# A change to a kernel

A Trainium2 kernel in raw Bass. Each change is traced through the code before it is run; then its result is given, and at the end why.

## The inputs

From the reference program:

~~~python
D_MODEL = 1024
BATCH = 1
SEQ = 512
DEPTH = 1
DEC_BATCH = 8
DEC_SEQ = 4
PAST_LEN = 4096
PAGE_SIZE = 128
D_MIX = D_MODEL
D_CONV = D_MIX // 2
CONV_GROUPS = 8
CONV_W = 3
D_MLSTM = D_MIX - D_CONV
MLSTM_HEADS = 4
MLSTM_DH = D_MLSTM // MLSTM_HEADS
MLSTM_CHUNK = 64
D_IN = 3 * D_CONV + 4 * D_MLSTM + 2 * MLSTM_HEADS
PEER_HEADS = 8
PEER_NKEYS = 128
PEER_NEXP = PEER_NKEYS * PEER_NKEYS
PEER_DKEY = 256
PEER_DHALF = PEER_DKEY // 2
PEER_TOPK = 16
PEER_BLOCK = 256
EPS = 1e-6
kernel_name = "hybrid_conv_mlstm_peer_adaln_step"
_drawn_inputs = setup_inputs
def setup_inputs(seed: int = 0) -> dict:
    key = jax.random.key(seed)
    ks = jax.random.split(key, 32)
    nrm = jax.random.normal
    f32 = jnp.float32
    D = D_MODEL
    return {
        "x_prompt": nrm(ks[0], (BATCH, SEQ, D), f32),
        "x_sample": nrm(ks[1], (DEC_BATCH, DEC_SEQ, D), f32),
        "c_prompt": nrm(ks[2], (BATCH, D), f32),
        "c_sample": nrm(ks[3], (DEC_BATCH, D), f32),
        "state_conv": 0.5 * nrm(ks[4], (DEPTH, DEC_BATCH, CONV_W - 1, D_CONV), f32),
        "state_mlstm_C": 0.1 * nrm(ks[5], (DEPTH, DEC_BATCH, MLSTM_HEADS, MLSTM_DH, MLSTM_DH), f32),
        "state_mlstm_n": 0.1 * nrm(ks[6], (DEPTH, DEC_BATCH, MLSTM_HEADS, MLSTM_DH), f32),
        "state_mlstm_m": 0.5 * nrm(ks[7], (DEPTH, DEC_BATCH, MLSTM_HEADS), f32),
        "w_mod": 0.5 * D ** -0.5 * nrm(ks[8], (DEPTH, D, 6 * D), f32),
        "b_mod": 0.02 * nrm(ks[9], (DEPTH, 6 * D), f32),
        "g_mix": 1.0 + 0.02 * nrm(ks[10], (DEPTH, D), f32),
        "w_in": D ** -0.5 * nrm(ks[11], (DEPTH, D, D_IN), f32),
        "w_conv": CONV_W ** -0.5 * nrm(ks[12], (DEPTH, CONV_W, D_CONV), f32),
        "b_i": 0.1 * nrm(ks[13], (DEPTH, MLSTM_HEADS), f32),
        "b_f": jnp.linspace(3.0, 6.0, MLSTM_HEADS, dtype=f32)[None, :] + 0.1 * nrm(ks[14], (DEPTH, MLSTM_HEADS), f32),
        "g_conv": 1.0 + 0.02 * nrm(ks[15], (DEPTH, D_CONV), f32),
        "g_mlstm": 1.0 + 0.02 * nrm(ks[16], (DEPTH, D_MLSTM), f32),
        "w_out": D_MIX ** -0.5 * nrm(ks[17], (DEPTH, D_MIX, D), f32),
        "g_ffn": 1.0 + 0.02 * nrm(ks[18], (DEPTH, D), f32),
        "w_pq": D ** -0.5 * nrm(ks[19], (DEPTH, D, PEER_HEADS * PEER_DKEY), f32),
        "sub_keys": PEER_DHALF ** -0.5 * nrm(ks[20], (DEPTH, 2, PEER_HEADS, PEER_NKEYS, PEER_DHALF), f32),
        "u_tab": D ** -0.5 * nrm(ks[21], (DEPTH, PEER_NEXP, D), f32),
        "v_tab": nrm(ks[22], (DEPTH, PEER_NEXP, D), f32),
        "g_final": 1.0 + 0.02 * nrm(ks[23], (D,), f32),
    }
def setup_inputs(seed=0):
    import zlib
    import numpy as np
    out = dict(_drawn_inputs(seed))
    spreads = {}
    factors = {'g_conv': 50.509, 'g_mlstm': 50.652, 'g_final': 25.113, 'g_ffn': 14.475}
    for name, (base, spread) in spreads.items():
        noise = np.random.default_rng([zlib.crc32(name.encode()), seed]).standard_normal(out[name].shape)
        drawn = base * np.exp(spread * noise) if base else spread * noise
        out[name] = __import__('jax').numpy.asarray(drawn.astype(out[name].dtype))
    for name, factor in factors.items():
        out[name] = (out[name] * factor).astype(out[name].dtype)
    return out
~~~

## The kernel

This version passes the check below. Parts that the changes do not touch are left out, as marked.

~~~python
from contextlib import ExitStack
import concourse.bass as bass
from concourse import mybir
F32 = mybir.dt.float32
F32R = mybir.dt.float32r
BF16 = mybir.dt.bfloat16
U32 = mybir.dt.uint32
ALU = mybir.AluOpType
ACT = mybir.ActivationFunctionType
AXX = mybir.AxisListType.X
P = 128
D = 1024
KT = D // P
TP = 512
NB, NL = 8, 4
TS = NB * NL
T = TP + TS
HF = T // 2
NH = 4
DH = 128
DC = 512
CT = DC // P
NSEQ = 1 + NB
PH, PK = 8, 16
NKEY = 128
HP = 2 * PH
MODS = [4, 5, 6, 7, 0, 1, 2, 3] + list(range(8, 24))
NMA, NMS, NMOD = 8, 20, 24
PAIR_AFTER = {n: NMA + i for i, n in enumerate((1, 2, 3, 5, 6, 7, 9, 10, 11, 13, 14, 15))}
NQ, NC, NOUT, NPQ = 16, 12, KT, HP
U_CONV = 1 + NQ
U_OUT = U_CONV + NC
U_PQ = U_OUT + NOUT
NU = U_PQ + NPQ
RAW = 6
TABS = 4
GR = 32 + NH
LOWEST = -3.0e38
BIG = 1.0e30
EPS = 1e-6
VEC = {}
# ... lines 42 to 46 left out
NVEC = _at
EOFF = [0, 512, 896, 1152]
EW = 1280
NCH = NKEY
GRP = 8
NT = 2 * NCH
TD = T - P - TS
STILES = [TD, 0, 128, 256]
NST = len(STILES)
RAGGED = 16 + 15 * 8
TB = 32
NTB = TD // TB
STEP_TOK = TB // 4
NSTEP = TD // STEP_TOK
SPL = 4
UG = 6
PB = P * TS // P
NDOT = P + PB
NIT = 2 * NDOT
L2_DOTS = [0, 11, 22, 32, 46]
N_SHUF = 50
G_FIRST, G_SPAN = 51, 62
N_SWAP = 39
N_GELU = NCH + 2
GATE_BANKS = (4, 5, 7)
N_DIRECT = NCH - GRP
N_KEPT = N_DIRECT - GRP
GROUPS = [15, 14] + list(range(14))
N_FOLD = NCH + 40
AFTER_T, AFTER_S, AFTER_D, AFTER_ST = ([17, 21, 24, 27], [18, 22, 25, 28], [19, None, None, None], [20, 23, 26, None])
def weight_stream():
    order = [("mod", m, u) for m in range(NMA) for u in range(2)] + [("unit", 0, 0)]
    for n in range(1, U_CONV):
        order.append(("unit", n, 0))
        if n in PAIR_AFTER:
            order += [("mod", PAIR_AFTER[n], 0), ("mod", PAIR_AFTER[n], 1)]
    order += [("unit", n, 0) for n in range(U_CONV, U_PQ + 1)]
    order += [("mod", m, u) for m in range(NMS, NMOD) for u in range(2)]
    return order + [("unit", n, 0) for n in range(U_PQ + 1, NU)]
STREAM = weight_stream()
AT_MOD = {(i, u): p for p, (kind, i, u) in enumerate(STREAM) if kind == "mod"}
AT_UNIT = {i: p for p, (kind, i, u) in enumerate(STREAM) if kind == "unit"}
SQUARES_AT = {124: (0, 1), 125: (2, 3), 126: (4,)}
N_LASTGATE = G_FIRST + (NSTEP - 1) * G_SPAN // NSTEP
N_YT = NCH + 121
S_YX = 122
def gate_steps(n):
    return [st for st in range(NSTEP) if G_FIRST + st * G_SPAN // NSTEP == n]
def sparse_until(n):
    if n < NCH:
        return min(NDOT, L2_DOTS[-1] + 2 * NSTEP + 2 * (n - G_FIRST - G_SPAN))
    return NDOT + max(0, min(NDOT, (n - N_GELU) * 10 // 7))
def item_time(q):
    early = L2_DOTS[-1]
    if q < PB:
        return 7 + q
    if q < early:
        return N_SWAP + (q - PB) * 9 // (early - PB)
    if q < early + 2 * NSTEP:
        return G_FIRST + (q - early) // 2 * G_SPAN // NSTEP
    if q < NDOT:
        return G_FIRST + G_SPAN + (q - early - 2 * NSTEP) // 2
    return N_GELU + (q - NDOT) * 7 // 10
def gathers(m):
    return [q for q in range(NIT) if max(item_time(q) - (L2_DOTS[-1] <= q < L2_DOTS[-1] + 2 * NSTEP or q >= NDOT), 8) == m]
def build(nc, a, o):
    with ExitStack() as ctx:
        base, top = 17408, 229344
        ctx.enter_context(nc.sbuf_tensor("arena", [P, (top - 16512) // 4 - 8], F32))
        def at(name, shape, offset, dt=F32):
            n = 4
            for s in shape[1:]:
                n *= s
            assert base <= offset and offset + n <= top and offset % 32 == 0, (name, offset, n)
            return nc.alloc_sbuf_tensor_at(name, shape, dt, offset=offset)
        pos = [base]
        def keep(name, shape, dt=F32):
            n = 4
            for s in shape[1:]:
                n *= s
            t = at(name, shape, pos[0], dt)
            pos[0] += -(-n // 32) * 32
            return t
        xT = keep("xT", [P, KT, T])
        mod = keep("mod", [P, 6 * KT, NSEQ])
        amod = keep("amod", [P, 2, KT, NSEQ])
        vec = keep("vec", [P, NVEC])
        ident = keep("ident", [P, P])
        ones = keep("ones", [P, P])
        iota = keep("iota", [P, P])
        cmask = keep("cmask", [P, P])
        smask = keep("smask", [TS, TS])
        bmask = keep("bmask", [TS, NB])
        sel = keep("sel", [NH, NH, P])
        eps = keep("eps", [P, 1])
        idle = keep("idle", [P, 2])
        cT = keep("cT", [P, KT, NSEQ])
        pos_sq = pos[0]
        sq = keep("sq", [P, 2, T])
        rs = keep("rs", [P, T])
        fsel = keep("fsel", [P, CT + NH, GR])
        dsel = keep("dsel", [P, NH, GR])
        R0 = pos[0]
        MIX_AT = R0
        RAW_AT = R0 + 23392
        WS_AT = RAW_AT + RAW * 4096
        TAB_AT = R0
        SPL_AT = TAB_AT + 32768
        H_AT = SPL_AT + 32768
        Z_AT = H_AT + 34816
        C_AT = Z_AT + 34816
        TAIL = C_AT + 17408 + 8224 + 768
        TAIL += -TAIL % 32
        raw = at("raw", [P, RAW, KT, P], RAW_AT)
        wHi = at("wHi", [P, 2, KT, P], WS_AT, F32R)
        wLo = at("wLo", [P, 2, KT, P], WS_AT + 8192, F32R)
        assert WS_AT + 16384 <= H_AT
        hHi = at("hHi", [P, KT, T], H_AT, F32R)
        hLo = at("hLo", [P, KT, T], H_AT + 17408, F32R)
        zq = at("zq", [P, NH, T], Z_AT)
        zk = at("zk", [P, NH, T], Z_AT + 8704)
        zv = at("zv", [P, NH, T], Z_AT + 2 * 8704)
        zo = at("zo", [P, NH, T], Z_AT + 3 * 8704)
        hf = at("hf", [P, KT, T], C_AT)
        xc = at("xc", [P, CT, T], C_AT)
        bg = at("bg", [P, CT, T], C_AT + 8704)
        up = at("up", [P, CT, 2 + TP], C_AT + 17408)
        us = at("us", [P, CT, NB, 2 + NL], C_AT + 17408 + 8224)
        row_li = at("row_li", [P, T], TAIL)
        row_lf = at("row_lf", [NH, T], TAIL + 2176)
        row_t = at("row_t", [NH, T], TAIL + 2 * 2176)
        row_b = at("row_b", [NH, T], TAIL + 3 * 2176)
        row_r = at("row_r", [NH, T], TAIL + 4 * 2176)
        row_m = at("row_m", [NH, T], TAIL + 5 * 2176)
        row_z = rs[0:NH]
        small = at("small", [NH, 64], TAIL + 6 * 2176)
        gbias, m0 = small[:, 0:2], small[:, 2:10]
        wi = small[:, 10:10 + TS]
        wold = small[:, 42:50]
        mout = small[:, 50:59]
        bselr = at("bselr", [GR, NH, P], TAIL + 6 * 2176 + 256 + 2048, F32R)
        cp = at("cp", [P, CT, 2], WS_AT + 16384)
        cs = at("cs", [P, CT, NB, 2], WS_AT + 16384 + 32)
        grp = at("grp", [P, T], TAIL + 2176)
        erow = at("erow", [GR, T], TAIL + 2 * 2176)
        drow = at("drow", [GR, T], TAIL + 3 * 2176)
        grHi = at("grHi", [P, T], C_AT + 17408 + 2 * 2176, F32R)
        grLo = at("grLo", [P, T], C_AT + 17408 + 3 * 2176, F32R)
        gsel = at("gsel", [P, CT + NH, P], Z_AT + 8704, F32R)
        mp = [MIX_AT]
        def mix(name, shape, dt=F32):
            n = 4
            for s in shape[1:]:
                n *= s
            t = at(name, shape, mp[0], dt)
            mp[0] += -(-n // 32) * 32
            assert mp[0] <= RAW_AT, name
            return t
        ktok = mix("ktok", [P, NH + 1, DH])
        vtok = mix("vtok", [P, NH + 1, DH])
        vw = mix("vw", [P, NH, DH + 1])
        er = mix("er", [P, EW + TS])
# ... lines 209 to 214 left out
        n0 = mix("n0", [P, NH, NB])
        at_ = TAIL + 6 * 2176 + 256
        wib = at("wib", [P, NH, TS + NB], at_)
        qwi = at("qwi", [P, NH, TS], at_ + 640)
        qn = at("qn", [P, NH, TS], at_ + 1152)
        rcol = at("rcol", [P, 2, NH + 1, NH], at_ + 1664)
        nso = at("nso", [P, NH, NB], at_ + 1824)
        bsel = at("bsel", [8, CT, P], MIX_AT)
        c2 = at("c2", [P, KT, 2 * NSEQ], MIX_AT + 2048, F32R)
        ident2 = at("ident2", [2 * NSEQ, NSEQ], MIX_AT + 2048 + 576)
        id2 = at("id2", [2 * NSEQ, NSEQ], Z_AT + 4096)
        mrow = at("mrow", [NSEQ, 2, 2 * P], Z_AT)
        mrow2 = at("mrow2", [2 * NSEQ, 2, 2 * P], pos_sq)
        mHi = at("mHi", [P, 2, 2, KT, P], C_AT, F32R)
        mLo = at("mLo", [P, 2, KT, P], C_AT + 16384, F32R)
# ... lines 230 to 241 left out
        ug = at("ug", [P, UG, D], SPL_AT)
        ga = [at(f"ga{i}", [P, TD], (SPL_AT + 24576, SPL_AT + 24576 + 4 * TD, pos_sq + 6528)[i]) for i in range(3)]
        gate3 = at("gate3", [P, 3, TD], SPL_AT + 27648, BF16)
        a_s = at("a_s", [P, NDOT], SPL_AT + 30720)
        act_s = at("act_s", [P, NDOT], SPL_AT + 31360)
        eidx = at("eidx", [P, NDOT], SPL_AT + 32000, U32)
        tab = at("tab", [P, TABS, KT, P], TAIL)
        identR = at("identR", [P, P], TAIL + 16384, F32R)
        fold = at("fold", [P, TS], SPL_AT + 32640)
        zp = [Z_AT]
        def peer(name, shape, dt=F32):
            n = 4
            for q in shape[1:]:
                n *= q
            t = at(name, shape, zp[0], dt)
            zp[0] += -(-n // 32) * 32
            assert zp[0] <= C_AT + 26400, name
            return t
        ixt = peer("ixt", [P, 2, PK, PH], BF16)
        cand = peer("cand", [P, PH, RAGGED])
        tcur = peer("tcur", [P, PH, PK])
        pos16 = peer("pos16", [P, PH * PK], U32)
        pab = peer("pab", [P, PH * PK], U32)
        pabf = peer("pabf", [P, 2, PH * PK])
        pcut = peer("pcut", [P, PH * PK])
        pick = peer("pick", [P, 2, PH * PK], BF16)
        ranks = peer("ranks", [P, PK, PH * PK], BF16)
        eqa = peer("eqa", [P, PK, PH * PK], BF16)
        eqb = peer("eqb", [P, PK, PH * PK], BF16)
        ssum = peer("ssum", [P, NST * PH + 2])
        best = at("best", [P, 3, NST, PH * PK], pos_sq)
        best_b = at("best_b", [P, 3, PB], pos_sq + 3 * NST * PH * PK * 4)
        zp[0] = Z_AT
        stage = peer("stage", [P, 2, NKEY, TB])
        gate_rest = at("gate_rest", [P, TD], zp[0])
        oh2 = at("oh2", [P, 2, P, STEP_TOK], zp[0], BF16)
        w3 = at("w3", [P, 2, 3, P, STEP_TOK], zp[0] + 4096, BF16)
        oh1 = at("oh1", [P, P, STEP_TOK], pos_sq + 512, BF16)
        key8 = at("key8", [P, P, STEP_TOK], pos_sq + 512 + 2048, BF16)
        idx12 = at("idx12", [P, 2, TD], pos_sq + 512 + 4096, BF16)
        assert 512 + 4096 + 4 * TD <= 3 * NST * PH * PK * 4
        zp[0] = Z_AT
        actHi0 = peer("actHi0", [P, GRP, TD], F32R)
        actLo0 = peer("actLo0", [P, GRP, TD], F32R)
        gt = peer("gt", [P, 2, NTB, 4, TB])
        gin = peer("gin", [P, 4, TD])
        kept = at("kept", [P, GRP, TD], C_AT + 26400 - 4 * GRP * TD)
        assert zp[0] <= C_AT + 26400 - 4 * GRP * TD
        actHi = [actHi0, at("actHi1", [P, GRP, TD], H_AT, F32R)]
        actLo = [actLo0, at("actLo1", [P, GRP, TD], H_AT + 12288, F32R)]
        ysm = at("ysm", [P, KT, TS], H_AT + 26624)
        y_b = peer("y_b", [P, D])
        assert zp[0] - 4 * D >= Z_AT + KT * T * 4
        yo = at("yo", [P, KT, T], Z_AT)
        ga_dram = nc.dram_tensor("gelu_scratch", (NCH, P, TD), F32, kind="Internal").ap()
        gt_dram = nc.dram_tensor("gate_scratch", (NCH // 4, P, NTB, 4 * TB), F32, kind="Internal").ap()
        ps = ctx.enter_context(nc.psum_tensor("ps", [P, 8, 512], F32))
        def pair(n):
            s = 0 if U_CONV <= n < U_OUT else 2 * (n % 2)
            return ps[:, s:s + 2, 0:HF]
        def bcast_pair(i):
            s = 6 * (i % 2)
            return ps[:, s:s + 2, 0:HF]
# ... lines 305 to 307 left out
        def late_bank(n):
            return (0, 1, 6, 7)[n % 4]
        def sem(name):
            return ctx.enter_context(nc.semaphore(name))
# ... lines 312 to 421 left out
        def linker(eng, s):
            n = [0]
            def link(ins):
                n[0] += 1
                ins.then_inc(s, 1)
                eng.wait_ge(s, n[0])
            return link
        def col(name, i=0):
            return vec[:, VEC[name][0] + i:VEC[name][0] + i + 1]
        def span(name):
            return vec[:, VEC[name][0]:VEC[name][1]]
        def smp(ap):
            return ap.rearrange("p k (b l) -> p k b l", l=NL)
        def over(ap, n):
            return ap.unsqueeze(len(ap.shape)).broadcast_to(list(ap.shape) + [n])
        block = ctx.enter_context(nc.Block())
# ... lines 438 to 440 left out
            def load(p):
                if p >= RAW:
                    kind, i, u = STREAM[p - RAW]
                    if kind == "unit":
                        sp.wait_ge(s_wlo, i + 1)
                    elif NMA <= i < NMS:
                        sp.wait_ge(s_mlo, 2 * (i - NMA) + u + 1)
                    else:
                        sp.wait_ge(s_modp, i + 1)
                sp.dma_start(raw[:, p % RAW], a["w"][p]).then_inc(s_raw[p % RAW], 16)
# ... lines 451 to 482 left out
            def table(n):
                if n >= TABS:
                    sp.wait_ge(s_tlo, n - TABS + 1)
                sp.dma_start(tab[:, n % TABS], a["tab"][n].rearrange("p (k e) -> p k e", k=KT)).then_inc(s_tab[n % TABS], 16)
            def gelu_back(c):
                if c >= 4:
                    sp.wait_ge(s_gcp, c + GRP - 3)
                sp.dma_start(gin[:, c % 4], ga_dram[c]).then_inc(s_gin[c % 4], 16)
            def gates_back(q):
                if q >= 2:
                    sp.wait_ge(s_alo, 4 * (q - 1))
                sp.dma_start(gt[:, q % 2], gt_dram[2 * GROUPS[q // 2] + q % 2].rearrange("p b (c t) -> p b c t", c=4)).then_inc(s_gt[q % 2], 16)
# ... lines 495 to 566 left out
            def lo_part(n):
                pool.wait_ge(s_thi, n + 1)
                pool.tensor_tensor(tLo[:, n % SPL], tab[:, n % TABS], tHi[:, n % SPL].bitcast(F32), ALU.subtract).then_inc(s_tlo, 1)
            def gather(q):
                if q == 0:
                    pool.wait_ge(s_hr, 1)
                if q == 0 or q == PB:
                    pool.wait_ge(s_eidx, 1 if q == 0 else 2)
                if q >= UG:
                    pool.wait_ge(s_item, q - UG + 1)
                pool.indirect_dma_start(ug[:, q % UG, :], None, a["urows"] if q < NDOT else a["vrows"],
                                        bass.IndirectOffsetOnAxis(ap=eidx[:, q % NDOT:q % NDOT + 1], axis=0)).then_inc(s_ug[q % UG], 16)
# ... lines 579 to 583 left out
        def _(pe):
            mm = nc.tensor.matmul
            def square_sum(r):
                pe.wait_ge(s_ssq, KT * (r + 1))
                for h in range(2):
                    last = mm(ps[:, 4 + h, 0:HF], ones[:], rs[:, h * HF:(h + 1) * HF], start=True, stop=True)
                last.then_inc(s_nrm, 1)
# ... lines 591 to 605 left out
            def mod_bank(m):
                if m < NMA:
                    return m % 2
                return 4 + m % 2 if m < NMS else 6
            def mod_rows(m):
                p = AT_MOD[m, 0] % RAW
                for u in range(2):
                    q = AT_MOD[m, u]
                    pe.wait_ge(s_raw[q % RAW], 16 * (q // RAW + 1))
                if m >= NMS:
                    pe.wait_ge(s_modr, m)
                elif m >= 2:
                    pe.wait_ge(s_modr, m - 1)
                for k in range(KT):
                    last = mm(ps[0:NSEQ, mod_bank(m), 0:2 * P], cT[:, k, :], raw[:, p:p + 2, k, :], start=(k == 0), stop=(k == KT - 1))
                last.then_inc(s_modp, 1)
            def mod_rows_split(m):
                pe.wait_ge(s_mlo, 2 * (m - NMA + 1))
                pe.wait_ge(s_modr, m - 1)
                for k in range(KT):
                    for w in (mLo, mHi[:, m % 2]):
                        last = mm(ps[0:2 * NSEQ, mod_bank(m), 0:2 * P], c2[:, k, :], w[:, :, k, :],
                                  start=(k == 0 and w is mLo), stop=(k == KT - 1 and w is not mLo))
                last.then_inc(s_modp, 1)
            def mod_columns(m):
                bank, c = (6 if m < NMA // 2 else m // 2, 18 * (m % 4 if m < NMA // 2 else m % 2)) if m < NMA else (7, 18 * (m - (NMA if m < NMS else NMS)))
                pe.wait_ge(s_modr, m + 1)
                for u in range(2):
                    if NMA <= m < NMS:
                        last = mm(ps[:, bank, c + NSEQ * u:c + NSEQ * (u + 1)], mrow2[:, m % 2, u * P:(u + 1) * P], ident2[:],
                                  start=True, stop=True)
                    else:
                        last = mm(ps[:, bank, c + NSEQ * u:c + NSEQ * (u + 1)], mrow[:, m % 2, u * P:(u + 1) * P],
                                  ident[0:NSEQ, 0:NSEQ], start=True, stop=True)
                last.then_inc(s_modt, 1)
# ... lines 641 to 671 left out
            def conv_unit(n):
                if n is not None:
                    unit(n, n)
            def group_sum(i):
                for slot, src in ((0, i), (1, CT + i)):
                    pe.wait_ge(s_gsq, 2 * i + slot + 1)
                    for q in range(2):
                        last = mm(ps[0:GR, q, 0:HF], fsel[:, src, :], sq[:, slot, q * HF:(q + 1) * HF],
                                  start=(slot == 0), stop=(slot == 1))
                last.then_inc(s_gst, 1)
            def state_product(h, small_bank, banks):
                pe.wait_ge(s_vw, h + 1)
                pe.wait_ge(s_hm, h + 1)
                for i in range(NH):
                    mm(small_bank[:, 0:DH + 1], ktok[:, i, :], vw[:, i, :], start=(i == 0), stop=(i == NH - 1))
                mm(small_bank[:, 136:136 + NB], ktok[0:TS, NH, :], wsm[:], start=True, stop=True)
                for i, b in enumerate(banks):
                    last = mm(ps[:, b, :], ktok[0:TS, NH, :], vsm[:, 4 * i:4 * i + 4, :], start=True, stop=True)
                last.then_inc(s_stp, 1)
            def group_rows_out(i):
                if i >= 2:
                    pe.wait_ge(s_y, i - 1)
                for h in range(2):
                    if i == 0:
                        pe.wait_ge(s_glo, h + 1)
                    for x in (grHi, grLo):
                        last = mm(bcast_pair(i)[:, h], gsel[:, i, :], x[:, h * HF:(h + 1) * HF],
                                  start=(x is grHi), stop=(x is grLo))
                last.then_inc(s_gbc, 1)
            for h in range(NH):
# ... lines 702 to 710 left out
                nc.tensor.transpose(ps[0:TS, 2, P:2 * P], zv[:, h, TP:T], ident[:]).then_inc(s_tok, 1)
                mm(ps[:, 6, :], sel[:, h, :], row_m[:, 0:TP], start=True, stop=True)
                mm(ps[:, 5, 320:320 + TS], sel[:, h, :], row_m[:, TP:T], start=True, stop=True).then_inc(s_bc, 1)
                conv_unit(AFTER_T[h])
                pe.wait_ge(s_tokc, h + 1)
                pe.wait_ge(s_er, h + 1)
                for i, (b, c) in enumerate(((3, 0), (4, 0), (5, 0), (4, 384))):
                    mm(ps[:, b, c:c + TP - i * P], zk[:, h, i * P:(i + 1) * P], zq[:, h, i * P:TP], start=True, stop=True)
                mm(ps[0:TS, 5, 256:256 + TS], zk[:, h, TP:T], zq[:, h, TP:T], start=True, stop=True).then_inc(s_sp, 1)
                if h:
                    pe.wait_ge(s_ev, AFTER_T[h] + 1)
# ... lines 722 to 725 left out
                for i in range(NH):
                    mm(ps[:, 6, i * P:TP], vtok[:, i, :], er[:, EOFF[i]:EOFF[i] + TP - i * P],
                       start=(i == 0), stop=(i == NH - 1))
                pe.wait_ge(s_c0, 16 * (h + 1))
                pe.wait_ge(s_qn, 1)
                for b in range(NB):
                    mm(ps[:, 2, 256 + b * NL:256 + (b + 1) * NL], csb[:, b, :], qwi[:, h, b * NL:(b + 1) * NL],
                       start=(b == 0), stop=False)
                mm(ps[:, 2, 256:256 + TS], vtok[0:TS, NH, :], er[0:TS, EW:EW + TS], start=False, stop=True).then_inc(s_num, 1)
                if h == 0:
                    pe.wait_ge(s_mods, 1)
                for i in range(NH):
                    mm(ps[0:GR, 7, i * P:TP], dsel[:, h, :], er[:, EOFF[i]:EOFF[i] + TP - i * P],
                       start=(h == 0 and i == 0), stop=(h == NH - 1 and i == NH - 1))
                mm(ps[0:GR, 5, 288:288 + TS], dsel[:, h, :], qn[:, h, :], start=True, stop=False)
                mm(ps[0:GR, 5, 288:288 + TS], dsel[0:TS, h, :], er[0:TS, EW:EW + TS], start=False, stop=True).then_inc(s_den, 1)
                conv_unit(AFTER_D[h])
                if h < NH - 1:
# ... lines 744 to 766 left out
            def query(j):
                n = U_PQ + j
                unit(n, n - 1, 2 * KT if j == 0 else None)
            def key_scores(j):
                pe.wait_ge(s_ev, U_PQ + j + 1)
                if j == 1:
                    pe.wait_ge(s_mods, 2)
                if j >= 2:
                    pe.wait_ge(s_sc, j - 1)
                b = 4 + 2 * (j % 2)
                for i, t0 in enumerate(STILES):
                    mm(ps[:, b, i * P:(i + 1) * P], qT[:, j % 2, t0:t0 + P], keys[:, j, :], start=True, stop=True)
                mm(ps[:, b + 1, 0:P], q_b[:, j % 2], keys[:, j, :], start=True, stop=True).then_inc(s_scp, 1)
            for j in range(HP):
                query(j)
# ... lines 782 to 786 left out
            def sparse_h(parts):
                for k in range(KT):
                    for i in range(2):
                        last = mm(h_rows[:, k * P:(k + 1) * P], parts[i][:, k], identR[:], start=(i == 0), stop=(i == 1))
                last.then_inc(s_hr, 1)
            def product(n, hi_in, lo_in, bank, ready=None):
                pe.wait_ge(s_tlo, n + 1)
                for k in range(KT):
                    hi, lo = tHi[:, n % SPL, k, :], tLo[:, n % SPL, k, :]
                    if ready is not None:
                        pe.wait_ge(s_alo, ready + k)
                    for w, x, first, end in ((lo, hi_in, k == 0, False), (hi, hi_in, False, False),
                                             (hi, lo_in, False, k == KT - 1)):
                        last = mm(ps[:, bank, 0:TD], w, x[:, k, 0:TD], start=first, stop=end)
                last.then_inc(s_prod, 1)
            def gate_product(st):
                pe.wait_ge(s_oh, st + 1)
                for part in range(2):
                    i = 2 * st + part
                    if i >= len(GATE_BANKS):
                        pe.wait_ge(s_gev, i - len(GATE_BANKS) + 1)
                    for t in range(4):
                        for piece in range(3):
                            last = mm(ps[:, GATE_BANKS[i % 3], t * P:(t + 1) * P], oh2[:, st % 2, :, 4 * part + t],
                                      w3[:, st % 2, piece, :, 4 * part + t], start=(piece == 0), stop=(piece == 2))
                    last.then_inc(s_gmm, 1)
            for n in range(NCH):
                pe.wait_ge(s_gelu, n + 1)
                product(n, hHi, hLo, n % 2)
                if n == 3:
                    pe.wait_ge(s_idr, 1)
                    pe.wait_ge(s_hb, 1)
                    sparse_h((h_b[:, 0], h_b[:, 1]))
                if n == N_SHUF:
                    pe.wait_ge(s_best, 1)
                    for q in range(3):
                        for i in range(1, NST):
                            last = nc.tensor.transpose(ps[:, 4 + q, (i - 1) * P:i * P], best[:, q, i, :], ident[:])
                    last.then_inc(s_bestT, 1)
                if n == N_SWAP:
                    pe.wait_ge(s_item, PB)
                    sparse_h((hHi[:, :, TD:TP], hLo[:, :, TD:TP]))
                for st in gate_steps(n):
                    gate_product(st)
            pe.wait_ge(s_gelu, NCH + 1)
            for n in range(NCH, NT):
# ... lines 833 to 840 left out
                if n == N_FOLD:
                    pe.wait_ge(s_yb, 1)
                    pe.wait_ge(s_flush, n - NCH - 1)
                    for k in range(KT):
                        last = mm(ps[:, late_bank(n + 2), k * TS:(k + 1) * TS], y_b[:, k * P:(k + 1) * P], fold[:],
                                  start=True, stop=True)
                    last.then_inc(s_fold, 1)
                if n == N_YT:
# ... lines 849 to 854 left out
        def _(act):
            link = linker(act, s_ach)
            f = nc.scalar.activation
            def square(r, k):
                if r:
                    act.wait_ge(s_x1, KT * (r - 1) + k + 1)
                if k >= 2 or r:
                    act.wait_ge(s_ssq, KT * r + k - 1)
                f(sq[:, k % 2], xT[:, k], ACT.Square).then_inc(s_sq, 1)
            def rms(r):
                act.wait_ge(s_nrm, r + 1)
                f(rs[:].rearrange("p (h t) -> p h t", h=2), ps[:, 4:6, 0:HF], ACT.Sqrt, bias=eps[:], scale=1.0 / D).then_inc(s_rms, 1)
            def hi_part(n):
                if n >= NU:
                    return
                p = AT_UNIT[n]
                act.wait_ge(s_raw[p % RAW], 16 * (p // RAW + 1))
                if n >= 2:
                    act.wait_ge(s_pj, n - 1)
                nc.scalar.copy(wHi[:, n % 2], raw[:, p % RAW]).then_inc(s_whi, 1)
            def h_hi_samples(r, k0, k1):
                act.wait_ge(s_smp, 3 if r else k0 // 4 + 1)
                nc.scalar.copy(hHi[:, k0:k1, TP:T], hf[:, k0:k1, TP:T]).then_inc(s_hhs, 1)
            def h_hi(r, k):
                act.wait_ge(s_xn, KT * r + k + 1)
                f(hHi[:, k, 0:TP], hf[:, k, 0:TP], ACT.Identity, bias=mod[:, 3 * r * KT + k, 0:1]).then_inc(s_hhi, 1)
            def evacuate(n, out, func=ACT.Identity, scale=1.0):
                act.wait_ge(s_pj, n + 1)
                f(out.rearrange("p (h t) -> p h t", h=2), pair(n), func, scale=scale).then_inc(s_ev, 1)
# ... lines 884 to 888 left out
            def mod_rows_out(m):
                act.wait_ge(s_modp, m + 1)
                if m >= 2:
                    act.wait_ge(s_modt, m - 1)
                rows, n = (mrow2, 2 * NSEQ) if NMA <= m < NMS else (mrow, NSEQ)
                b = m % 2 if m < NMA else 4 + m % 2 if m < NMS else 6
                f(rows[:, m % 2], ps[0:n, b, 0:2 * P], ACT.Identity).then_inc(s_modr, 1)
            def mod_hi(m):
                if m >= NMS:
                    return
                if m >= NMA + 2:
                    act.wait_ge(s_modp, m - 1)
                for u in range(2):
                    p = AT_MOD[m, u]
                    act.wait_ge(s_raw[p % RAW], 16 * (p // RAW + 1))
                    nc.scalar.copy(mHi[:, m % 2, u], raw[:, p % RAW]).then_inc(s_mhi, 1)
            for m in range(NMA):
# ... lines 906 to 913 left out
                if m == NMA - 2:
                    hi_part(0)
            for part in range(2):
                h_hi_samples(0, 4 * part, 4 * part + 4)
                for k in range(4 * part, 4 * part + 4):
                    h_hi(0, k)
                if part == 0:
                    hi_part(1)
            act.wait_ge(s_hlo, KT)
# ... lines 923 to 961 left out
            def group_squares(i):
                act.wait_ge(s_conv, i + 1)
                if i:
                    act.wait_ge(s_gst, i)
                f(sq[:, 0], xc[:, i], ACT.Square).then_inc(s_gsq, 1)
                act.wait_ge(s_hm, i + 1)
                f(sq[:, 1], zq[:, i], ACT.Square).then_inc(s_gsq, 1)
# ... lines 969 to 986 left out
            nc.scalar.copy(gsel[0:8, 0:CT, :], bselr[0:8].bitcast(F32))
            nc.scalar.copy(gsel[32:GR, CT:, :], bselr[32:GR].bitcast(F32)).then_inc(s_gsel, 1)
            f(idle[:, 0:1], eps[:], ACT.Sqrt)
            group_squares(NH - 1)
            act.wait_ge(s_drow, 1)
            f(drow[32:GR], drow[32:GR], ACT.Square, scale=EPS ** 0.5).then_inc(s_dsq, 1)
            act.wait_ge(s_gsum, 1)
            for h in range(2):
# ... lines 995 to 1020 left out
            def t_hi(n):
                act.wait_ge(s_tab[n % TABS], 16 * (n // TABS + 1))
                nc.scalar.copy(tHi[:, n % SPL], tab[:, n % TABS]).then_inc(s_thi, 1)
            def gelu_copy(c):
                act.wait_ge(s_alo, c - 1)
                if c < 2 * GRP:
                    act.wait_ge(s_gelu, N_KEPT + c - GRP + 3)
                else:
                    act.wait_ge(s_gin[c % 4], 16 * ((c - 2 * GRP) // 4 + 1))
                nc.scalar.copy(ps[:, 4 + c % 2, 0:TD], kept[:, (c + 1) % GRP] if c < 2 * GRP else gin[:, c % 4]).then_inc(s_gcp, 1)
            def act_hi(c):
                act.wait_ge(s_a32, c + 1)
                nc.scalar.copy(actHi[c // GRP % 2][:, c % GRP], ps[:, 4 + c % 2, 0:TD]).then_inc(s_ahi, 1)
            def scores_out(j):
                act.wait_ge(s_scp, j + 1)
                b, g = 4 + 2 * (j % 2), TS * (j // 2 % 4)
                f(sc[:, :, j, :], ps[:, b, :].rearrange("p (i n) -> p i n", i=NST), ACT.Identity)
                f(sc_b[g:g + TS, j // 8 * 2 + j % 2, :], ps[g:g + TS, b + 1, 0:P], ACT.Identity).then_inc(s_sc, 1)
# ... lines 1039 to 1059 left out
            def gate_store(b, i):
                q = slice(i * NCH // 16, (i + 1) * NCH // 16)
                act.dma_start(gt_dram[q, :, b, :].rearrange("q p (c t) -> p q c t", c=4),
                              stage[:, b % 2, i * P // 4:(i + 1) * P // 4].rearrange("p (q c) t -> p q c t", c=4)).then_inc(s_gst2[b % 2], 16)
            for n in range(NCH):
# ... lines 1065 to 1082 left out
                for st in gate_steps(n):
# ... lines 1084 to 1086 left out
                    for part in range(2):
                        i, t0 = 2 * st + part, STEP_TOK * j + 4 * part
                        act.wait_ge(s_gmm, i + 1)
                        f(stage[:, b % 2, :, t0:t0 + 4],
                          ps[:, GATE_BANKS[i % 3], :].rearrange("p (t c) -> p c t", c=P), ACT.Identity).then_inc(s_gev, 1)
                    if j == 3:
                        act.wait_ge(s_gev, 2 * (st + 1))
                    if st >= 3:
                        gate_store((st - 3) // 4, (st - 3) % 4)
# ... lines 1096 to 1121 left out
        def _(v):
            link = linker(v, s_dch)
            tt, tsc, stt = nc.vector.tensor_tensor, nc.vector.tensor_scalar, nc.vector.scalar_tensor_tensor
            def add_square(r, k):
                v.wait_ge(s_sq, KT * r + k + 1)
                if k == 0:
                    nc.vector.tensor_copy(rs[:], sq[:, 0]).then_inc(s_ssq, 1)
                else:
                    v.wait_ge(s_ssq, KT * r + k)
                    tt(rs[:], rs[:], sq[:, k % 2], ALU.add).then_inc(s_ssq, 1)
            def sample_mod(r, func, m):
                hs = smp(hf[:, :, TP:T])
                return tt(hs, hs, over(m, NL), func)
            def norm_tile(r, k):
                stt(hf[:, k, 0:TP], xT[:, k, 0:TP], amod[:, r, k, 0:1], rs[:, 0:TP], ALU.mult, ALU.mult).then_inc(s_xn, 1)
            def lo_tile(r, k):
                v.wait_ge(s_hhi, (2 * KT if r else 0) + k + 1)
                stt(hLo[:, k, 0:TP], hf[:, k, 0:TP], mod[:, 3 * r * KT + k, 0:1], hHi[:, k, 0:TP].bitcast(F32),
                    ALU.add, ALU.subtract).then_inc(s_hlo, 1)
            def normed_samples():
                link(nc.vector.reciprocal(rs[:], rs[:]))
                link(tt(hf[:, :, TP:T], xT[:, :, TP:T], rs[:, TP:T].unsqueeze(1).broadcast_to([P, KT, TS]), ALU.mult))
            def shift_samples(r, k0, k1):
                hs = smp(hf[:, k0:k1, TP:T])
                tt(hs, hs, over(mod[:, 3 * r * KT + k0:3 * r * KT + k1, 1:NSEQ], NL), ALU.add).then_inc(s_smp, 1)
            def lo_samples(r, k0, k1):
                v.wait_ge(s_hhs, 3 if r else k0 // 4 + 1)
                tt(hLo[:, k0:k1, TP:T], hf[:, k0:k1, TP:T], hHi[:, k0:k1, TP:T].bitcast(F32), ALU.subtract)
            def make_first_h():
# ... lines 1151 to 1158 left out
                for part in range(2):
                    k0, k1 = 4 * part, 4 * part + 4
                    v.wait_ge(s_modt, NMA // 2 + 2 * (part + 1))
                    mod_part(k0, k1, 2 + part, 0)
                    shift_samples(0, k0, k1)
# ... lines 1164 to 1166 left out
            def make_second_h():
                v.wait_ge(s_rms, 2)
                normed_samples()
                link(sample_mod(1, ALU.mult, amod[:, 1, :, 1:NSEQ]))
                shift_samples(1, 0, KT)
                norm_tile(1, 0)
                norm_tile(1, 1)
                lo_samples(1, 0, KT)
                for k in range(KT):
                    if k + 2 < KT:
                        norm_tile(1, k + 2)
                    lo_tile(1, k)
            def mod_part(k0, k1, bank, c):
                link(tt(mod[:, k0:k1], ps[:, bank, c:c + (k1 - k0) * NSEQ].rearrange("p (k s) -> p k s", s=NSEQ),
                        over(vec[:, VEC["b_mod"][0] + k0:VEC["b_mod"][0] + k1], NSEQ), ALU.add))
# ... lines 1182 to 1229 left out
            tt(wold, m0, ml, ALU.subtract)
            tt(wi.rearrange("p (b l) -> p b l", l=NL), over(m0, NL), ms, ALU.subtract).then_inc(s_rows, 1)
            gv = grp[0:GR].rearrange("p (h t) -> p h t", h=2)
            v.wait_ge(s_rowx, 1)
# ... lines 1234 to 1239 left out
            link(tt(qwi[:], zq[:, :, TP:T], wib[:, :, 0:TS], ALU.mult))
            tt(smp(qn[:]), smp(qwi[:]), over(n0[:], NL), ALU.mult).then_inc(s_qn, 1)
            v.wait_ge(s_modt, NMS)
            mod_part(2 * KT, 5 * KT, 7, 0)
# ... lines 1244 to 1263 left out
            def group_add(i):
                v.wait_ge(s_gst, i + 1)
                link(tt(gv, gv, ps[0:GR, 0:2, 0:HF], ALU.add))
                v.sem_inc(s_gacc, 1)
            def small_state(h, bank):
                nc.vector.tensor_copy(cst[:, h], bank[:, 0:DH])
                nc.vector.tensor_copy(npo[:, h:h + 1], bank[:, DH:DH + 1])
                return tt(nso[:, h], nso[:, h], bank[:, 136:136 + NB], ALU.add)
            for h in range(NH):
# ... lines 1273 to 1286 left out
                link(tsc(vsw[:], vtok[0:TS, NH, :], rcol[0:TS, 1, NH, h:h + 1], None, ALU.mult))
                tt(vsm[:], vsw[:].unsqueeze(1).broadcast_to([TS, NB, DH]), over(bmask[:], DH), ALU.mult).then_inc(s_vw, 1)
                v.wait_ge(s_ex, h + 1)
                for i in range(NH):
# ... lines 1291 to 1320 left out
            tt(dsm, erow[32:GR, TP:T], dsm, ALU.max)
            stt(dp, ps[32:GR, 7, :], -1.0, dp, ALU.mult, ALU.max).then_inc(s_drow, 1)
            tt(nso[:, NH - 1], n0[:, NH - 1], wib[:, NH - 1, TS:TS + NB], ALU.mult)
            v.wait_ge(s_dsq, 1)
# ... lines 1325 to 1338 left out
            def mixer_lo(k):
                v.wait_ge(s_hhi, KT + k + 1)
                tt(hLo[:, k], (xc if k < CT else zq)[:, k % 4], hHi[:, k].bitcast(F32), ALU.subtract).then_inc(s_hlo, 1)
# ... lines 1342 to 1365 left out
            def dot(q):
                slot = q % UG
                v.wait_ge(s_ug[slot], 16 * (q // UG + 1))
                stt(ug[:, slot], ug[:, slot], 1.0, h_rows, ALU.mult, ALU.mult, accum_out=a_s[:, q:q + 1]).then_inc(s_item, 1)
            def row_add(q):
                slot, k = q % UG, q - NDOT
                v.wait_ge(s_ug[slot], 16 * (q // UG + 1))
                if k in (0, PB):
                    tsc(y_rows, ug[:, slot], act_s[:, k:k + 1], None, ALU.mult).then_inc(s_item, 1)
                else:
                    v.wait_ge(s_item, q)
                    stt(y_rows, ug[:, slot], act_s[:, k:k + 1], y_rows, ALU.mult, ALU.add).then_inc(s_item, 1)
# ... lines 1378 to 1420 left out
            def retrieve(nh, m, x, top, where, some):
                nk = nh * PK
                cand_, tcur_, pos_, pab_ = cand[:, 0:nh], tcur[:, 0:nh], pos16[:, 0:nk], pab[:, 0:nk]
                pabf_, pcut_, ixt_ = pabf[:, :, 0:nk], pcut[:, 0:nk], ixt[:, :, :, 0:nh]
                nc.vector.tensor_copy(ixt_, x.rearrange("p (h two) k -> p two k h", two=2))
                halves = m.rearrange("p (h two) k -> p h two k", two=2)
                tt(cand_[:, :, 0:16], halves[:, :, 0, 0:1].broadcast_to([P, nh, PK]), halves[:, :, 1, :], ALU.add)
                link(tt(cand_[:, :, 16:RAGGED].rearrange("p h (a b) -> p h a b", b=8), over(halves[:, :, 0, 1:PK], 8),
                        halves[:, :, 1, 0:8].unsqueeze(2).broadcast_to([P, nh, PK - 1, 8]), ALU.add))
                some(1)
                for h in range(nh):
# ... lines 1432 to 1446 left out
                some(5)
                tt(top.rearrange("p (h k) -> p h k", k=PK), tcur_, over(tcur_[:, :, 0], PK),
                   ALU.subtract).then_inc(s_top, 1)
                link(tsc(pab_, pos_, 8.0, 8.0, ALU.max, ALU.subtract))
# ... lines 1451 to 1461 left out
                for w, e in enumerate(both):
                    last = tt(e, ranks[:, :, 0:nk], pick[:, w, 0:nk].unsqueeze(1).broadcast_to([P, PK, nk]), ALU.is_equal)
                link(last)
                for w, e in enumerate(both):
                    four = e.rearrange("p r (k h) -> p r k h", h=nh)
                    last = tt(four, four, ixt_[:, w].unsqueeze(2).broadcast_to([P, PK, PK, nh]), ALU.mult)
                link(last)
                some(7)
# ... lines 1470 to 1477 left out
            def indices(out, where):
                stt(out, where[0], float(NKEY), where[1], ALU.mult, ALU.add).then_inc(s_eidx, 1)
            for g in range(P // TS):
                nc.vector.tensor_copy(fold[TS * g:TS * (g + 1), :], ident[TS * g:TS * (g + 1), TS * g:TS * (g + 1)])
            link(nc.vector.tensor_copy(ranks[:], iota[:, 0:PK].unsqueeze(2).broadcast_to([P, PK, PH * PK])))
            where = [best_b[:, 1], best_b[:, 2]]
            retrieve(2, m16_b[:], ix_b[:], best_b[:, 0], where, lambda part: None)
            indices(eidx[:, 0:PB], where)
            for i in range(NST):
                where = [best[:, 1, i, :], best[:, 2, i, :]]
                retrieve(PH, m16[:, i], ix[:, i], best[:, 0, i, :], where, lambda part: sparse(L2_DOTS[i] + part * (L2_DOTS[i + 1] - L2_DOTS[i]) // 8))
                if i == 0:
                    indices(eidx[:, PB:], where)
                sparse(L2_DOTS[i + 1])
            v.wait_ge(s_gexp, 1)
            w_ = best[:, 0].rearrange("p i (h k) -> p (i h) k", k=PK)
            w_b = best_b[:, 0].rearrange("p (h k) -> p h k", k=PK)
            nc.vector.tensor_reduce(ssum[:, 0:NST * PH], w_, AXX, ALU.add)
            link(nc.vector.tensor_reduce(ssum[:, NST * PH:], w_b, AXX, ALU.add))
            link(nc.vector.reciprocal(ssum[:], ssum[:]))
            tt(w_b, w_b, over(ssum[:, NST * PH:], PK), ALU.mult)
            tt(w_, w_, over(ssum[:, 0:NST * PH], PK), ALU.mult).then_inc(s_best, 1)
            v.wait_ge(s_bestT, 1)
            for q in range(2):
                nc.vector.tensor_copy(idx12[:, q], ps[:, 5 + q, 0:TD])
            nc.vector.tensor_copy(key8[:], over(iota[:], STEP_TOK))
            link(nc.vector.tensor_copy(gate3[:, 0], ps[:, 4, 0:TD]))
            link(tt(gate_rest[:], ps[:, 4, 0:TD], gate3[:, 0], ALU.subtract))
            link(nc.vector.tensor_copy(gate3[:, 1], gate_rest[:]))
            link(tt(gate_rest[:], gate_rest[:], gate3[:, 1], ALU.subtract))
            link(nc.vector.tensor_copy(gate3[:, 2], gate_rest[:]))
            def one_hots(st):
                at_ = slice(STEP_TOK * st, STEP_TOK * (st + 1))
                def along_keys(of_tokens):
                    return of_tokens.unsqueeze(1).broadcast_to([P, P, STEP_TOK])
                if st >= 2:
                    v.wait_ge(s_gmm, 2 * (st - 1))
                tt(oh2[:, st % 2], key8[:], along_keys(idx12[:, 1, at_]), ALU.is_equal)
                if st:
                    v.wait_ge(s_oh, st)
                link(tt(oh1[:], key8[:], along_keys(idx12[:, 0, at_]), ALU.is_equal))
                for piece in range(3):
                    last = tt(w3[:, st % 2, piece], oh1[:], along_keys(gate3[:, piece, at_]), ALU.mult)
                last.then_inc(s_oh, 1)
            for st in range(NSTEP):
                one_hots(st)
                sparse(L2_DOTS[-1] + 2 * (st + 1))
            def act_32(c):
                if c < GRP:
                    v.wait_ge(s_gelu, N_DIRECT + c + 3)
                else:
                    v.wait_ge(s_gcp, c - GRP + 1)
                v.wait_ge(s_gt[c // 4 % 2], 16 * (c // 8 + 1))
                a32 = ps[:, 4 + c % 2, 0:TD].rearrange("p (b t) -> p b t", t=TB)
                tt(a32, a32,
                   gt[:, c // 4 % 2, :, c % 4, :], ALU.mult).then_inc(s_a32, 1)
            def act_lo(c):
                v.wait_ge(s_ahi, c + 1)
                g, k = c // GRP % 2, c % GRP
                tt(actLo[g][:, k], ps[:, 4 + c % 2, 0:TD], actHi[g][:, k].bitcast(F32), ALU.subtract).then_inc(s_alo, 1)
            sparse(sparse_until(NCH - GRP))
            v.wait_ge(s_gev, 2 * NSTEP)
# ... lines 1540 to 1544 left out
            def flush(s):
                k = s % KT
                v.wait_ge(s_prod, NCH + s + 1)
                if s >= KT:
                    v.wait_ge(s_flush, s - KT + 1)
                stt(xT[:, k, 0:TD], ps[:, late_bank(s), 0:TD], mod[:, 5 * KT + k, 0:1], xT[:, k, 0:TD],
                    ALU.mult, ALU.add).then_inc(s_flush, 1)
            def sparse_out(k):
                return stt(xT[:, k, TD:TP], y_rows[:, k * P:(k + 1) * P], mod[:, 5 * KT + k, 0:1], xT[:, k, TD:TP], ALU.mult, ALU.add)
            def samples_out():
                v.wait_ge(s_fold, 1)
                b = late_bank(N_FOLD + 2)
                link(tt(smp(ysm[:]), smp(ps[:, b, 0:KT * TS].rearrange("p (k t) -> p k t", t=TS)),
                        over(mod[:, 5 * KT:6 * KT, 1:NSEQ], NL), ALU.mult))
                v.sem_inc(s_ysum, 1)
                return tt(xT[:, :, TP:T], xT[:, :, TP:T], ysm[:], ALU.add)
# ... lines 1561 to 1592 left out
def kernel(**inputs):
# ... lines 1594 to 1597 left out
    def tiles(v):
        return v.reshape(-1, P).T
    def units(w):
        return w.reshape(KT, P, -1, P).transpose(2, 1, 0, 3)
# ... lines 1602 to 1625 left out
    outs = {"y": (P, KT, T), "conv_p": (P, CT, 2), "conv_s": (P, CT, NB, 2), "C_p": (P, NH, DH), "n_p": (P, NH),
            "C_s": (P, NH, NB, DH), "n_s": (P, NH, NB), "m": (NH, NSEQ)}
    nc = bacc.Bacc("TRN2", target_bir_lowering=False, num_devices=1)
    arrays = {k: np.ascontiguousarray(v) for k, v in arrays.items()}
    a = {k: nc.dram_tensor("in_" + k, v.shape, mybir.dt.from_np(v.dtype), kind="ExternalInput").ap() for k, v in arrays.items()}
    o = {k: nc.dram_tensor("out_" + k, s, F32, kind="ExternalOutput").ap() for k, s in outs.items()}
# ... lines 1632 to 1643 left out
~~~

## The check

Each version is built for the chip and then run in the instruction-level simulator with its race detector on. The run must end, and the outputs must be finite and agree with the reference within bounds. A version can fail by a data race, a semaphore race, a deadlock, NaN or inf, wrong values, a read of memory that it has not written, or a refusal by the build. The simulator fills memory that was never written with NaN and refuses most reads of bytes that still belong to an earlier tile. The race detector takes semaphore waits and drains, with what follows from them, as order. Queue order serves between TensorE's matmuls and transposes, except in the row-tile case below; on another engine it does not order a compute instruction's write after an earlier compute instruction's read, whatever the distance. It also counts as data races, when nothing orders them, two engines on one PSUM bank and 32-partition quadrant, reads included; two matmuls from different row tiles of one tiling mode into one bank and quadrant; and two Pool instructions in which different Q7 cores both read or both write the same 16 partitions, the cores being counted from each operand's start partition. A wait on an engine's compute instruction covers its earlier compute instructions. Most reads of SBUF or PSUM bytes last written under another tensor's name are refused, padding included.

## Change 1, to the kernel above

~~~diff
--- before.py
+++ after.py
@@ -146,9 +146,10 @@
         rs = keep("rs", [P, T])
         fsel = keep("fsel", [P, CT + NH, GR])
         dsel = keep("dsel", [P, NH, GR])
-        R0 = pos[0]
+        R0 = pos[0] + 64
+        assert R0 % 256 == 0 or R0 % 128 == 0
         MIX_AT = R0
-        RAW_AT = R0 + 23392
+        RAW_AT = R0 + 23424
         WS_AT = RAW_AT + RAW * 4096
         TAB_AT = R0
         SPL_AT = TAB_AT + 32768
@@ -184,7 +185,7 @@
         wi = small[:, 10:10 + TS]
         wold = small[:, 42:50]
         mout = small[:, 50:59]
-        bselr = at("bselr", [GR, NH, P], TAIL + 6 * 2176 + 256 + 2048, F32R)
+        bselr = at("bselr", [GR, NH, P], TAIL + 6 * 2176 + 256 + 1952, F32R)
         cp = at("cp", [P, CT, 2], WS_AT + 16384)
         cs = at("cs", [P, CT, NB, 2], WS_AT + 16384 + 32)
         grp = at("grp", [P, T], TAIL + 2176)
@@ -274,10 +275,10 @@
         zp[0] = Z_AT
         stage = peer("stage", [P, 2, NKEY, TB])
         gate_rest = at("gate_rest", [P, TD], zp[0])
-        oh2 = at("oh2", [P, 2, P, STEP_TOK], zp[0], BF16)
-        w3 = at("w3", [P, 2, 3, P, STEP_TOK], zp[0] + 4096, BF16)
-        oh1 = at("oh1", [P, P, STEP_TOK], pos_sq + 512, BF16)
-        key8 = at("key8", [P, P, STEP_TOK], pos_sq + 512 + 2048, BF16)
+        oh2 = at("oh2", [P, 2, STEP_TOK // 2, P, 2], zp[0], BF16)
+        w3 = at("w3", [P, 2, 3, STEP_TOK // 2, P, 2], zp[0] + 4096, BF16)
+        oh1 = at("oh1", [P, STEP_TOK // 2, P, 2], pos_sq + 512, BF16)
+        key2 = at("key2", [P, P, 2], pos_sq + 512 + 2048, BF16)
         idx12 = at("idx12", [P, 2, TD], pos_sq + 512 + 4096, BF16)
         assert 512 + 4096 + 4 * TD <= 3 * NST * PH * PK * 4
         zp[0] = Z_AT
@@ -806,9 +807,13 @@
                     if i >= len(GATE_BANKS):
                         pe.wait_ge(s_gev, i - len(GATE_BANKS) + 1)
                     for t in range(4):
-                        for piece in range(3):
-                            last = mm(ps[:, GATE_BANKS[i % 3], t * P:(t + 1) * P], oh2[:, st % 2, :, 4 * part + t],
-                                      w3[:, st % 2, piece, :, 4 * part + t], start=(piece == 0), stop=(piece == 2))
+                        out, pair_, one = ps[:, GATE_BANKS[i % 3], t * P:(t + 1) * P], 2 * part + t // 2, t % 2
+                        keys_, pieces = oh2[:, st % 2, pair_, :, one], w3[:, st % 2, :, pair_, :, one]
+                        if t == 0:
+                            mm(out, keys_, pieces[:, 0], start=True, stop=False)
+                        k = 1 if t == 0 else 0
+                        last = mm(out.unsqueeze(1).broadcast_to([P, 3 - k, P]), keys_, pieces[:, k:3], start=False, stop=True,
+                                  skip_group_check=True)
                     last.then_inc(s_gmm, 1)
             for n in range(NCH):
                 pe.wait_ge(s_gelu, n + 1)
@@ -1500,7 +1505,7 @@
             v.wait_ge(s_bestT, 1)
             for q in range(2):
                 nc.vector.tensor_copy(idx12[:, q], ps[:, 5 + q, 0:TD])
-            nc.vector.tensor_copy(key8[:], over(iota[:], STEP_TOK))
+            nc.vector.tensor_copy(key2[:], over(iota[:], 2))
             link(nc.vector.tensor_copy(gate3[:, 0], ps[:, 4, 0:TD]))
             link(tt(gate_rest[:], ps[:, 4, 0:TD], gate3[:, 0], ALU.subtract))
             link(nc.vector.tensor_copy(gate3[:, 1], gate_rest[:]))
@@ -1508,14 +1513,16 @@
             link(nc.vector.tensor_copy(gate3[:, 2], gate_rest[:]))
             def one_hots(st):
                 at_ = slice(STEP_TOK * st, STEP_TOK * (st + 1))
+                keys_ = key2[:].unsqueeze(1).broadcast_to([P, STEP_TOK // 2, P, 2])
                 def along_keys(of_tokens):
-                    return of_tokens.unsqueeze(1).broadcast_to([P, P, STEP_TOK])
+                    pairs_ = of_tokens.rearrange("p (q two) -> p q two", two=2)
+                    return pairs_.unsqueeze(2).broadcast_to([P, STEP_TOK // 2, P, 2])
                 if st >= 2:
                     v.wait_ge(s_gmm, 2 * (st - 1))
-                tt(oh2[:, st % 2], key8[:], along_keys(idx12[:, 1, at_]), ALU.is_equal)
+                tt(oh2[:, st % 2], keys_, along_keys(idx12[:, 1, at_]), ALU.is_equal)
                 if st:
                     v.wait_ge(s_oh, st)
-                link(tt(oh1[:], key8[:], along_keys(idx12[:, 0, at_]), ALU.is_equal))
+                link(tt(oh1[:], keys_, along_keys(idx12[:, 0, at_]), ALU.is_equal))
                 for piece in range(3):
                     last = tt(w3[:, st % 2, piece], oh1[:], along_keys(gate3[:, piece, at_]), ALU.mult)
                 last.then_inc(s_oh, 1)
~~~

### Trace

1. Hunks in order.
   - `R0` moves up 64 bytes with a new assert. `RAW_AT` becomes `R0 + 23424`, so all overlays from `MIX_AT` to `TAIL` shift.
   - `bselr` moves 96 bytes down relative to `TAIL`.
   - `oh2`, `w3` and `oh1` become token-pair major with two tokens innermost. `key8` becomes `key2 [P, P, 2]`.
   - `gate_product` (banks 4, 5, 7, `s_gmm`): one start matmul for t = 0, then one matmul per token whose output repeats the 128 columns.
   - The `key8` copy becomes a `key2` copy. `one_hots` uses four-dim operands.

2. Does the assert hold? The printed `keep` sizes after base 17408 are: xT 17408, mod 1728, amod 576, four 512s, smask 128, bmask 32, sel 2048, eps 32, idle 32, cT 288, sq 4352, rs 2176, fsel 1152, dsel 576. These reach 49984 plus `vec`. `NVEC` is left out. 49984 + 64 = 50048 = 391 × 128, so the assert needs the padded `vec` to be a multiple of 128. The named vectors (b_mod 48, three norm gains of 8, conv weights 12, two gains of 4) suggest 92 floats, 368 bytes, padded to 384 = 3 × 128. The old `bselr` end gives a check: old R0 = 50368, TAIL = R0 + 161568 = 211936, plus 13056 + 256 + 2048 + 2048 is 229344, exactly `top`. A larger `vec` would have failed before, so 384 is the largest possible. The estimate is consistent, although the `VEC` lines are not printed.

3. Does everything fit at the top? New R0 is 50432 and TAIL is 212000 = 6625 × 32, so alignment adds nothing. `bselr` starts at 212000 + 15264 = 227264 and ends at 229312, under 229344. `identR` ends at 212000 + 16896 = 228896. Offset 15264 is 477 × 32, so the alignment test in `at` holds.

4. Does the lowered `bselr` hit `nso`? `rcol` is 2 × 5 × 4 × 4 = 160 bytes from `at_ + 1664`, ending at 1824. `nso` is 4 × 8 × 4 = 128 bytes, ending at `at_ + 1952`. `bselr` begins at exactly `at_ + 1952`. They abut without sharing a byte.

5. Does the larger `RAW_AT` crowd what follows? WS_AT is R0 + 23424 + 24576 = R0 + 48000, and WS_AT + 16384 = R0 + 64384, under H_AT = R0 + 65536. `cp` takes 32 bytes and `cs` 256, ending at R0 + 64672. The `mix` bound gains 32 bytes. `pos_sq` is before R0 and does not move: `ga2` ends at pos_sq + 6528 + 1536 = 8064, inside fsel/dsel, which end at 8256. Buffers in the omitted declarations are not shown; no printed relation is broken.

6. New shapes. STEP_TOK = 8. `oh2` is 2·4·128·2·2 = 4096 bytes, `w3` 12288 and `oh1` 2048, each unchanged, so `zp[0] + 4096` still clears `oh2`. `key2` takes 512 bytes at pos_sq + 2560..3072, inside the old `key8` span and clear of `idx12` at 4608.

7. Who writes `key2`, and over what? Its bytes were `best[:, 1, 1]`. PE transposes them for `s_bestT`, and `v.wait_ge(s_bestT, 1)` precedes the copy. The copy covers all 256 elements. The later `link(...)` on gate3 waits on a younger VectorE instruction and so covers the copies of `key2` and `idx12` before the first `one_hots`. Reading key2 early is therefore closed.

8. VectorE operands: `keys_` is [P,4,128,2] with a zero step on 4. `along_keys` turns [P,8] into [P,4,2], then [P,4,1,2], then [P,4,128,2]. Output `oh2[:, st % 2]` is [P,4,128,2]. Each has three free dims, which fits the three 3-D patterns. All are SBUF bf16, and comparisons of integers up to 127 are exact. Element (q, key, two) is the one-hot of token 2q + two, and `w3` follows the same index.

9. Reuse order in `one_hots`. st = 0 waits for nothing. st = 1 waits `s_oh` ≥ 1 before rewriting `oh1`, so the earlier multiplies are done. st = 2 waits `s_gmm` ≥ 2, which is both parts of step 0, before rewriting slot 0. The last, st = 47, waits ≥ 92 and rewrites slot 1 of step 45. `link` on `oh1` orders it before the three multiplies. The unlinked `oh2` write is covered by the later `s_oh` increment, which PE waits on.

10. Token mapping in `gate_product`: `pair_ = 2 * part + t // 2`, `one = t % 2`. part 0, t 0 gives token 0; part 0, t 3 gives pair 1, one 1, token 3; part 1, t 2 gives pair 3, one 0, token 6. All equal 4·part + t. `keys_` is [128,128] step 2; `pieces` is [128,3,128]; `pieces[:, k:3]` has 2 pieces at t = 0 and 3 otherwise. The moving size is 256 or 384, at most 512, and the output stays inside one bank.

11. Do the written bits give a sum? For t = 0 the start matmul clears the bits of the whole bank on all four quadrants, writes columns 0..127 and sets their bits; the next adds pieces 1 and 2. For t = 1 columns 128..255 have clear bits: the first visit of each column should overwrite and set the bit, and the second and third should add. The last, t = 3, touches columns 384..511, still clear. Starting only at t = 0 is thus right, since no other matmul comes between.

12. Does a column named three times within one instruction accumulate? The Trainium skill's PSUM page says a matmul without `first_mm` adds where the bit is set and overwrites where it is clear, element by element, and its TensorE page has columns streaming in one per cycle. Under that rule the three visits, 128 columns apart, sum in order. The skill does not say that a repeated output is forbidden for a matmul; its warning on repeated destinations is for DMA. An implementation that scattered the 384 products at once would keep one piece only. Would that fail? If the last piece alone survived, gates would be nearly zero and values wrong. The rule stated supports the sum; the simulator's treatment of a zero output step remains the one uncertainty. `skip_group_check=True` addresses the missing start for t ≥ 1.

13. Counts and banks: `last.then_inc(s_gmm, 1)` still fires once per part, on the final matmul. ScalarE waits `s_gmm` ≥ i + 1, and PE waits `s_gev` ≥ i − 2 before reusing one of three banks: at i = 3 it waits for 1, which frees bank 4. No collision and no cycle is added. fp32 order is piece 0, 1, 2 as before.

14. Weighing: addresses, ordering, counts and shapes close. The riskiest access is the PSUM output with a zero step. It closes on the element-wise accumulate rule, with `start=True` only at t = 0. A possible fault there would be wrong values or a builder refusal; neither is shown by a line. The forecast is that the version passes.

Verdict before the run: it passes the check (chance of passing: 68 in 100).

### Result

The version was refused by the build.

~~~text
AssertionError: Matmult output 0 (ps): the access pattern [[4096, 128], [0, 2], [1, 128]] ([step, count] pairs, steps in elements) names some elements more than once. No semaphore wait can go between two writes of one instruction, and bass does not define which of them stays (an accumulating DMA loses additions). Name each element once, or split the instruction into several, each waiting for the one before to complete.
  line 1639, in kernel: build(nc, a, o)
  line 584, in build: @block.tensor
  line 835, in _: gate_product(st)
  line 815, in gate_product: last = mm(out.unsqueeze(1).broadcast_to([P, 3 - k, P]), keys_, pieces[:, k:3], start=False, stop=True,
~~~

## Trying a fix

The builder refuses matmul output 0, `ps`, with pattern [[4096, 128], [0, 2], [1, 128]]: 128 partitions, two visits at step 0, 128 adjacent columns. In `gate_product` at t = 0, k is 1, so `out.unsqueeze(1).broadcast_to([P, 3 - k, P])` names each of the 128 columns twice in one instruction. For t = 1 to 3, k is 0 and each column would be named three times. Change 1 introduced this line; before it, every piece had its own matmul. Step 12 judged the repeated output by the accumulation rule alone. A repair can give every piece its own instruction with a plain output, starting the group on piece 0 and stopping it on piece 2. The fault lies in this loop, so the pair-major `oh2`, `w3`, `oh1` and `key2` can stay. No other printed matmul repeats its output.

~~~diff
--- before.py
+++ after.py
@@ -810,9 +810,6 @@
                         out, pair_, one = ps[:, GATE_BANKS[i % 3], t * P:(t + 1) * P], 2 * part + t // 2, t % 2
                         keys_, pieces = oh2[:, st % 2, pair_, :, one], w3[:, st % 2, :, pair_, :, one]
-                        if t == 0:
-                            mm(out, keys_, pieces[:, 0], start=True, stop=False)
-                        k = 1 if t == 0 else 0
-                        last = mm(out.unsqueeze(1).broadcast_to([P, 3 - k, P]), keys_, pieces[:, k:3], start=False, stop=True,
-                                  skip_group_check=True)
+                        for piece in range(3):
+                            last = mm(out, keys_, pieces[:, piece], start=(piece == 0), stop=(piece == 2))
                     last.then_inc(s_gmm, 1)
             for n in range(NCH):
~~~

Each matmul now names its 128 columns once, and three of them per token sum the pieces as the passing kernel did. A start at t = 1 to 3 clears only written bits, after the earlier token's group is complete. `s_gmm` still rises once per part. The remaining risk is in what the refusal hid: the four-dim VectorE operands, built after this block, and the moved overlays against left-out declarations. The printed arithmetic closes for both, so a pass is likely. Chance of passing: 86 in 100.

The patched version passed the check.

The run confirms the repair for the check; the patched version was not run on a chip. The patch cures the fault, since no output names a column twice. It gives up the folding: 12 matmuls per part instead of 5. The paired layouts, `key2` and the moved addresses stay, none tested alone. The words "by the accumulation rule alone" in the text before that run are not exact: step 12 also cited columns streaming in one per cycle.

## Why change 1 failed

The rule comes from the message: one instruction's output may name each element once, because no semaphore wait can go between two writes of one instruction. Adding into PSUM through the written bits is no exception to it, and `skip_group_check=True` did not prevent the refusal. Before the change, `for piece in range(3)` gave each piece its own matmul with a plain 128-column slice as output, so the sum was made across three instructions.

On a chip. The build refuses this version, so no program exists and nothing reaches a chip.

The trace in hindsight. Step 12 went wrong. It found the right place, "a column named three times within one instruction", and even noted the DMA warning on repeated destinations. It then closed the question on the accumulate rule of `has_written`, which describes a matmul meeting an element, and did not establish that one instruction may name that element repeatedly.

The printed `broadcast_to([P, 3 - k, P])` on an output was enough to doubt that the builder would accept it. Step 14 named a builder refusal as possible but forecast a pass. Its "It closes on the element-wise accumulate rule" repeats the error of step 12.

Step 11 is also loose: "the second and third should add" supposes an order of visits inside one instruction, which the message does not grant. Step 13's "fp32 order is piece 0, 1, 2 as before" rests on the same supposition; in the patched version three instructions in queue order supply it. Step 12 also says that `skip_group_check=True` addresses the missing start; no printed line shows what that flag covers.

To carry over. When a change reshapes an instruction's output, for example to fold several accumulating matmuls into one, write out the output's [step, count] pairs: a step of 0 with a count above 1, or rows longer than the step between them, names elements more than once. The rule in the message is that each element be named once, and this builder refused the step of 0 even where the target is an accumulating PSUM bank.
